# A change to a kernel

A Trainium2 kernel in raw Bass. Each change is traced through the code before it is run; then its result is given, and at the end why.

## The inputs

From the reference program:

~~~python
D_MODEL = 1024
BATCH = 1
SEQ = 256
DEPTH = 1
DEC_BATCH = 8
DEC_SEQ = 8
PAST_LEN = 2048
PAGE_SIZE = 128
MIX_WIDTH = D_MODEL
MOBA_HEADS = 8
MOBA_HEAD_DIM = 64
D_MOBA = MOBA_HEADS * MOBA_HEAD_DIM
MOBA_BLOCK = 256
MOBA_TOPK = 3
Q_BLOCK = 32
ROPE_THETA = 500000.0
ROPE_DIMS = MOBA_HEAD_DIM // 4
GLA_HEADS = 4
GLA_DK = 64
GLA_DV = 128
D_GLA_K = GLA_HEADS * GLA_DK
D_GLA = GLA_HEADS * GLA_DV
GLA_GATE_RANK = 16
GLA_GATE_NORM = 16.0
GLA_CHUNK = 64
D_FF = 2816
N_SUBLAYERS = 3
ALPHA = (2.0 * DEPTH) ** 0.25
BETA = (8.0 * DEPTH) ** -0.25
LN_EPS = 1e-5
RMS_EPS = 1e-6
MIX_COLS = (D_MOBA, D_MOBA, D_MOBA, D_GLA_K, D_GLA_K, D_GLA, D_GLA, GLA_GATE_RANK)
MIX_SPLITS = tuple(int(s) for s in np.cumsum(MIX_COLS)[:-1])
D_MIX_IN = int(sum(MIX_COLS))
kernel_name = 'hybrid_moba_gla_macaron_step'
_drawn_inputs = setup_inputs
def setup_inputs(seed: int = 0) -> dict:
    key = jax.random.key(seed)
    ks = jax.random.split(key, 21)
    n_pages = PAST_LEN // PAGE_SIZE
    n_phys = (DEC_BATCH * n_pages * 5) // 4
    def nrm(k, shape, scale):
        return jax.random.normal(k, shape, jnp.float32) * scale
    page_table = jax.random.permutation(ks[5], n_phys)[:DEC_BATCH * n_pages]
    page_table = page_table.reshape(DEC_BATCH, n_pages).astype(jnp.int32)
    return {
        'x_prompt': nrm(ks[0], (BATCH, SEQ, D_MODEL), 1.0),
        'x_sample': nrm(ks[1], (DEC_BATCH, DEC_SEQ, D_MODEL), 1.0),
        'cache_k': nrm(ks[2], (DEPTH, n_phys, PAGE_SIZE, MOBA_HEADS, MOBA_HEAD_DIM), 1.0),
        'cache_v': nrm(ks[3], (DEPTH, n_phys, PAGE_SIZE, MOBA_HEADS, MOBA_HEAD_DIM), 1.0),
        'state_gla': nrm(ks[4], (DEPTH, DEC_BATCH, GLA_HEADS, GLA_DK, GLA_DV), 1.0),
        'page_table': page_table,
        'c_prompt': nrm(ks[6], (BATCH, D_MODEL), 1.0),
        'c_sample': nrm(ks[7], (DEC_BATCH, D_MODEL), 1.0),
        'w_ada': nrm(ks[8], (DEPTH, D_MODEL, 3 * N_SUBLAYERS * D_MODEL), 0.5 * D_MODEL ** -0.5),
        'b_ada': nrm(ks[9], (DEPTH, 3 * N_SUBLAYERS * D_MODEL), 0.01),
        'ln_g': 1.0 + nrm(ks[10], (DEPTH, N_SUBLAYERS, D_MODEL), 0.01),
        'ln_b': nrm(ks[11], (DEPTH, N_SUBLAYERS, D_MODEL), 0.01),
        'w_ffn1_in': nrm(ks[12], (DEPTH, D_MODEL, 2 * D_FF), D_MODEL ** -0.5),
        'w_ffn1_out': nrm(ks[13], (DEPTH, D_FF, D_MODEL), BETA * D_FF ** -0.5),
        'w_mix_in': nrm(ks[14], (DEPTH, D_MODEL, D_MIX_IN), D_MODEL ** -0.5),
        'w_gk_up': nrm(ks[15], (DEPTH, GLA_GATE_RANK, D_GLA_K), GLA_GATE_RANK ** -0.5),
        'b_gk': nrm(ks[16], (DEPTH, D_GLA_K), 0.1),
        'gla_norm_g': 1.0 + nrm(ks[17], (DEPTH, GLA_DV), 0.01),
        'w_mix_out': nrm(ks[18], (DEPTH, MIX_WIDTH, D_MODEL), BETA * MIX_WIDTH ** -0.5),
        'w_ffn2_in': nrm(ks[19], (DEPTH, D_MODEL, 2 * D_FF), D_MODEL ** -0.5),
        'w_ffn2_out': nrm(ks[20], (DEPTH, D_FF, D_MODEL), BETA * D_FF ** -0.5),
    }
def setup_inputs(seed=0):
    import zlib
    import numpy as np
    out = dict(_drawn_inputs(seed))
    spreads = {}
    factors = {'ln_g': 3.106, 'gla_norm_g': 200.0, 'cache_v': 15.89, 'ln_b': 5.512, 'cache_k': 4.979}
    for name, (base, spread) in spreads.items():
        noise = np.random.default_rng([zlib.crc32(name.encode()), seed]).standard_normal(out[name].shape)
        drawn = base * np.exp(spread * noise) if base else spread * noise
        out[name] = __import__('jax').numpy.asarray(drawn.astype(out[name].dtype))
    for name, factor in factors.items():
        out[name] = (out[name] * factor).astype(out[name].dtype)
    return out
~~~

## The kernel

This version passes the check below. Parts that the changes do not touch are left out, as marked.

~~~python
from contextlib import ExitStack
import numpy as np
import concourse.bass as bass
from concourse import mybir
F32 = mybir.dt.float32
F32R = mybir.dt.float32r
I32 = mybir.dt.int32
ALU = mybir.AluOpType
ACT = mybir.ActivationFunctionType
X_AXIS = mybir.AxisListType.X
P = 128
D = 1024
KT = D // P
S = 256
NB, T = 8, 8
NS = NB * T
N = S + NS
TILES = [(0, P), (P, P), (S, NS)]
FF = 2816
FC = FF // P
H, HD = 8, 64
HP = H // 2
# ... lines 23 to 32 left out
NM = 9
NC = 1 + NB
ALPHA = 2.0 ** 0.25
LN_EPS, RMS_EPS = 1e-5, 1e-6
NEG = -1e30
STORED_MIX = 6
WORK = 9088
NPAIR = NB // 2
RING = 16
GROUPS = RING // 4
QR = H * T
CQ, CK, CV, CQG, CKG, CVG, CGG = 0, 4, 8, 12, 14, 16, 20
NCH = 24
SLOT = 2048
# ... lines 47 to 52 stand in the diff
        return 32
    return 32 * sum(1 for m in range(n % R, n + 1, R) if not MO <= m < MO + 2)
def is_ada(n):
    return n < F1 or (F1 <= n < O1 and (n - F1) % 2 == 1) or A2 <= n < MI
ADA_AT = {n: m for m, n in enumerate([n for n in range(END) if is_ada(n)])}
PAIR_AT = [0, 2, 1, 3] + list(range(4, 18))
WSLOTS = [n for n in range(END) if not is_ada(n)]
WPOS = {n: i for i, n in enumerate(WSLOTS)}
PARTS = [0 if is_ada(n) else 1 for n in range(END)]
def wbuf(n):
    return WPOS[n] % 2
def before_refill(n):
    return WSLOTS[WPOS[n] - 2] + 1 if WPOS[n] >= 2 else 0
def rounded(s, k):
# ... lines 67 to 69 left out
def mix_fills(k):
    fills = []
    if 3 <= k <= 6:
        fills += [("po", k - 3)]
# ... lines 74 to 94 left out
PAGE_GROUPS = [("k", 0, j, bi) for j in range(4) for bi in range(2)]
# ... lines 96 to 112 left out
for _i in range(NPAIR):
    _m = 4 * _i + 3
    FILLS += point_fills(_m) + point_fills(_m + 1)
    if _i:
        PAGE_GROUPS += [("v", _i - 1, g, 1) for g in range(4)]
        FILLS += [("pick", _i - 1)]
    FILLS += [("p", _i, q) for q in range(5)]
    for _j in range(4):
        if _i + 1 < NPAIR:
            PAGE_GROUPS += [("k", _i + 1, _j, bi) for bi in range(2)]
            FILLS += ([("own", _i + 1)] if _j == 3 else []) + key_fills(_i + 1, _j)
            FILLS += point_fills(_m + 2 + _j) if _j < 2 else []
        PAGE_GROUPS += [("v", _i, _j, 0)]
PAGE_GROUPS += [("v", NPAIR - 1, g, 1) for g in range(4)]
FILLS += [("pick", NPAIR - 1)]
GROUP_AT = {key: n for n, key in enumerate(PAGE_GROUPS)}
# ... lines 129 to 132 left out
def place_groups():
    queue, last, buf, before = [(MI + x) % R for x in range(R)] + [IN_H], {}, [], []
    for n in range(len(PAGE_GROUPS)):
# ... lines 136 to 165 left out
def shape_constants():
    p = np.arange(P)
    parts = {}
    parts["ident"] = np.eye(P)
    parts["comb"] = (np.arange(NC)[None] == p[:, None] % 32).astype(float)
    parts["mean"] = np.full((P, P), 1.0 / D)
    parts["gmean"] = np.full((P, P), 1.0 / GV)
    parts["eps"] = np.full((P, 1), LN_EPS)
# ... lines 174 to 180 left out
    parts["rot"] = rot
# ... lines 182 to 189 left out
    parts["cos"], parts["sin"] = cos, sin
# ... lines 191 to 193 left out
    parts["causal"] = np.concatenate([c1, c2], 1)
    c_, bi_, hh_, t_ = p // 32, p // 16 % 2, p // 8 % 2, p % 8
    own = np.full((P, NPAIR, NS), NEG)
    for r in range(P):
        for i in range(NPAIR):
            b = 2 * i + bi_[r]
            own[r, i, b * T:b * T + t_[r] + 1] = 0.0
    parts["own"] = own.reshape(P, -1)
    f = np.arange(4 * HD)[None]
    parts["diag"] = ((f // P == bi_[:, None]) & (f // HD % 2 == hh_[:, None])).astype(float)
    f = np.arange(HP * 2 * T)[None]
    parts["sel"] = ((f // 16 == c_[:, None]) & (f // 8 % 2 == bi_[:, None]) & (f % 8 == t_[:, None])).astype(float)
    tie = (np.arange(NBLK)[None, :] < np.arange(NBLK)[:, None]).astype(float)
    parts["tie"] = np.broadcast_to(tie.reshape(1, -1), (P, NBLK * NBLK))
    reset = np.ones((P, N))
    reset[:, [0] + [S + T * b for b in range(NB)]] = 0.0
    parts["reset"] = reset
# ... lines 211 to 214 left out
    parts["gmask"] = np.stack(masks, 1).reshape(P, -1).astype(float)
    parts["bmask"] = (np.arange(NB)[None] == q // T).astype(float)
    at, out = {}, []
    w = 0
    for name, a in parts.items():
# ... lines 220 to 223 left out
CAT, CTAB = shape_constants()
# ... lines 225 to 232 left out
def layer_kernel(nc, a, o):
    ctx = ExitStack()
    with ctx:
# ... lines 236 to 240 left out
        def C(name, rows=P):
            lo, hi = CAT[name]
            return cst[0:rows, lo:hi]
        with ExitStack() as weights:
            raw = sb("raw", [P, R, SLOT], F32, weights)
            wh = sb("wh", [P, 2, SLOT], F32R, weights)
            wl = sb("wl", [P, 2, SLOT], F32R, weights)
        ring = sb("ring", [P, RING, 512])
        kT = sb("kT", [P, 2, HP, 512])
        prob = sb("prob", [P, PAST])
        PT = sb("PT", [P, NPAGE, P])
        X = sb("X", [P, KT, N])
        Z = sb("Z", [P, KT, N])
# ... lines 254 to 256 left out
        Hh = sb("Hh", [P, KT, N], F32R)
        Hl = sb("Hl", [P, KT, N], F32R)
# ... lines 259 to 273 left out
        Qz = sb("Qz", [P, NB, HP, 32])
        knew = sb("knew", [P, HP, NS])
        vnew = sb("vnew", [P, H * HD])
        with ExitStack() as ffn:
            Gh = sb("Gh", [P, FC, N], F32R, ffn)
            Gl = sb("Gl", [P, FC, N], F32R, ffn)
        with ExitStack() as ends:
            sq = sb("sq", [P, 2, 2, N], F32, ends)
            xn = sb("xn", [P, 3, D], F32, ends)
            crow = sb("crow", [NC, D], F32, ends)
            csig = sb("csig", [NC, D], F32, ends)
            prow = sb("prow", [NPRM, P], F32, ends)
            scaled = sb("scaled", [P, KT, N], F32, ends)
        with ExitStack() as mixer:
            M = sb("M", [P, NCH, N], F32, mixer)
            W = sb("W", [P, WORK], F32, mixer)
            small = sb("small", [P, 192], F32, mixer)
        B = [ctx.enter_context(nc.psum_tensor(f"B{i}", [P, 512], F32)) for i in range(8)]
        OB = 2
        def split_view(t, n, kind):
            v = t[:, wbuf(n), :]
            if kind == "ffn_in":
                return v.rearrange("p (a k f) -> p a k f", a=2, k=KT)
            if kind == "wide":
                return v.rearrange("p (k f) -> p k f", k=KT)
            if kind == "ffn_out":
                return v[:, 0:11 * P].rearrange("p (k f) -> p k f", k=11)
            raise ValueError(kind)
        def raw_view(n):
            if n == MO:
                return M[:, :, :].rearrange("p c n -> p (c n)")[:, 0:SLOT]
            return W[:, 0:SLOT] if n == MO + 1 else raw[:, n % R, :]
        def landing(n):
            return landed_mo[n - MO] if MO <= n < MO + 2 else landed[n % R]
        def page_at(b, j):
            if b == IN_H:
                half = (pages_h, pages_l)[j // 2][:, HP:KT, :].rearrange("p c n -> p (c n)")
                return half[:, 512 * (j % 2):512 * (j % 2) + 512]
# ... lines 312 to 348 left out
        own_mask = C("own").rearrange("p (i s) -> p i s", i=NPAIR)
# ... lines 350 to 355 left out
        used = sem("used")
# ... lines 357 to 362 left out
        out_read = sem("out_read")
# ... lines 364 to 376 left out
        go_sq, go_r, go_o, go_hi, go_done = sem("go_sq"), sem("go_r"), sem("go_o"), sem("go_hi"), sem("go_done")
# ... lines 378 to 398 left out
        class At:
            def __init__(self, n0=0, i=0, step=0):
                self.n0, self.i = n0 + i * step, None
            def __call__(self, f, off=0):
                return f(self.n0 + off)
# ... lines 404 to 407 left out
        def _(sp):
# ... lines 409 to 412 left out
            mix_out = a["w_mix_out"].rearrange("(k p) f -> p k f", p=P)
            def wait_used(n):
                kind, i, g, bi = PAGE_GROUPS[n]
# ... lines 416 to 419 left out
            def wait_free(t):
                n = t.n0
                if n == MO:
                    wait_used(LAST_GROUP[IN_M])
                elif n == MO + 1:
                    wait_used(LAST_GROUP[IN_W])
                elif MO + 2 <= n < F2 + 2:
                    wait_used(LAST_GROUP[n % R])
                elif n >= R and is_ada(n - R):
                    sp.wait_ge(used, n - R + 1)
                elif n >= R:
                    sp.wait_ge(lo_ready, t(split_through, -R))
            def load_wide(t, src, c):
                c = c if isinstance(c, int) else sp.snap(c)
                dst = raw_view(t.n0).rearrange("p (k f) -> p k f", k=KT)
                wait_free(t)
                for ks in (slice(0, 4), slice(4, 8)):
                    sp.dma_start(dst[:, ks, :], src[:, ks, bass.ds(c, 256)]).then_inc(landing(t.n0), 16)
            def load_ada(n):
                turn, half = divmod(ADA_AT[n], 2)
                pair = PAIR_AT[turn]
                dst = raw[:, n % R, :].rearrange("p (k f) -> p k f", k=4)
                wait_free(At(n))
                for x in range(2):
                    sp.dma_start(dst[:, 2 * x:2 * x + 2, :],
                                 ada[:, 4 * half + 2 * x:4 * half + 2 * x + 2, 512 * pair:512 * pair + 512]
                                 ).then_inc(landed[n % R], 16)
            def load_ffn_in(t, src, c):
                c = c if isinstance(c, int) else sp.snap(c)
                dst = raw[:, t.n0 % R, :].rearrange("p (a k f) -> p a k f", a=2, k=KT)
                wait_free(t)
                for h in range(2):
                    sp.dma_start(dst[:, h, :, :], src[:, :, h, bass.ds(c, P)]).then_inc(landed[t.n0 % R], 16)
            def load_ffn_out(t, src, half, c):
                c = c if isinstance(c, int) else sp.snap(c)
                dst = raw[:, t.n0 % R, 0:11 * P].rearrange("p (k f) -> p k f", k=11)
                wait_free(t)
                for lo, hi in ((0, 6), (6, 11)):
                    sp.dma_start(dst[:, lo:hi, :], src[:, 11 * half + lo:11 * half + hi, bass.ds(c, P)]
                                 ).then_inc(landed[t.n0 % R], 16)
            def load_pages(n):
                kind, i, g, bi = PAGE_GROUPS[n]
# ... lines 462 to 467 left out
                if GROUP_BEFORE[n] is not None:
                    wait_used(GROUP_BEFORE[n])
                elif b == IN_H:
                    sp.wait_ge(used, MI + 12)
                elif b == IN_M:
                    sp.wait_ge(tp_filled, FILL_AT[("po", 3)] + 1)
# ... lines 474 to 492 left out
                    load_ffn_in(At(F1 + 2 * j, i, 4), ffn_in[0], i * 256 + P * j)
                    load_ada(F1 + 4 * i + 2 * j + 1)
                if i == 1:
                    sp.dma_start(cst[:, EARLY:], a["ctab"][:, EARLY:]).then_inc(s_cst, 16)
                    sp.dma_start(wrg[:, :, :], a["w_mix_in"][:, MIX - RANK:MIX].rearrange("(k p) f -> p k f", p=P)
                                 ).then_inc(s_gla, 16)
                    sp.dma_start(wgk[:, :], a["w_gk_up"]).then_inc(s_gla, 16)
                    sp.dma_start(pages[:, :], a["page_table"]).then_inc(s_pg, 16)
            for i in range(4):
                for j in range(4):
                    load_ffn_out(At(O1 + j, i, 4), ffn_out[0], j % 2, i * 256 + P * (j // 2))
            for k in range(6):
                load_ada(A2 + k)
            for n in range(12):
# ... lines 507 to 515 stand in the diff
            for k in range(2):
                load_ffn_in(At(F2 + k), ffn_in[1], P * k)
            for i in range(5):
                for j in range(4):
                    load_ffn_in(At(F2 + 2 + j, i, 4), ffn_in[1], i * 512 + P * (2 + j))
            for i in range(4):
                for j in range(4):
                    load_ffn_out(At(O2 + j, i, 4), ffn_out[1], j % 2, i * 256 + P * (j // 2))
            for n, (half, t) in enumerate(Y_GROUPS):
                t0, tn = TILES[t]
                if n in Y_ON_ACT:
                    sp.wait_ge(y_act, y_copies(n, True))
                else:
                    sp.wait_ge(y_dve, y_copies(n, False))
                fs = slice(512 * half, 512 * half + 512)
                dst = o["y_prompt"][t0:t0 + tn, fs] if t < 2 else o["y_sample"][:, fs]
                sp.dma_start(dst, xn[0:tn, t, fs]).then_inc(y_stored, 16)
# ... lines 533 to 535 left out
        def _(pe):
            ident = C("ident")
            def wait_high(t):
                pe.wait_ge(hi_ready, t(split_through))
            def wait_low(t):
                pe.wait_ge(lo_ready, t(split_through))
            def product(out, t, high, low, xh, xl, start, stop, low_waited):
# ... lines 543 to 548 left out
                for k, w in enumerate(low):
                    m = pe.matmul(out, w, xh[k], start=False, stop=stop and k == last)
                return m
            def first_slot(t, kind, b0, s):
                vh, vl = split_view(wh, t.n0, kind), split_view(wl, t.n0, kind)
# ... lines 554 to 556 left out
                for h in range(2):
                    for k in range(KT):
# ... lines 559 to 561 left out
                        pe.matmul(B[b0 + h][:, 0:N], part(vh, h, k), Hh[:, k, :], start=(k == 0), stop=False)
                        pe.matmul(B[b0 + h][:, 0:N], part(vh, h, k), Hl[:, k, :], start=False, stop=False)
                wait_low(t)
                for h in range(2):
                    for k in range(KT):
                        m = pe.matmul(B[b0 + h][:, 0:N], part(vl, h, k), Hh[:, k, :], start=False, stop=(k == KT - 1))
                m.then_inc(used, 1)
            def pair_slot(t, kind, b0):
                vh, vl = split_view(wh, t.n0, kind), split_view(wl, t.n0, kind)
                wait_high(t)
                xh, xl = [Hh[:, k, :] for k in range(KT)], [Hl[:, k, :] for k in range(KT)]
                for h in range(2):
                    if kind == "ffn_in":
                        high, low = [vh[:, h, k, :] for k in range(KT)], [vl[:, h, k, :] for k in range(KT)]
                    else:
# ... lines 577 to 582 stand in the diff
                wait_high(t)
                ks = range(11 * half, 11 * half + 11)
                product(B[bank][:, 0:N], t, [vh[:, k, :] for k in range(11)], [vl[:, k, :] for k in range(11)],
                        [Gh[:, k, :] for k in ks], [Gl[:, k, :] for k in ks],
                        half == 0, half == 1, False).then_inc(used, 1)
            def ada_slot(n):
                pair, half = divmod(ADA_AT[n], 2)
                v = raw[:, n % R, :].rearrange("p (k f) -> p k f", k=4)
                if half == 0 and pair >= 2:
                    pe.wait_ge(ada_row, pair - 1)
                pe.wait_ge(landed[n % R], landed_need(n))
                for k in range(4):
                    m = pe.matmul(B[4 + pair % 2][32 * k:32 * k + 32, :], cpk[:, 4 * half + k, :], v[:, k, :],
                                  start=(half == 0), stop=(half == 1))
                m.then_inc(used, 1)
# ... lines 598 to 604 left out
            def hidden_out(base, read):
                for i in range(4):
                    for j in range(4):
                        if j % 2 == 0:
                            pe.wait_ge(out_read, i * 2 + (read + j // 2 - 1))
# ... lines 610 to 629 left out
            def x_tile(k):
                if k == 2:
                    pe.wait_ge(out_read, 1)
# ... lines 633 to 660 left out
            for i in range(11):
                for j in range(2):
                    pe.wait_ge(out_read, i * 2 + (READ["F1"] + j - 1))
                    if i == 0 and j == 0:
                        first_slot(At(F1), "ffn_in", 0, 0)
                    else:
                        pair_slot(At(F1 + 4 * i + 2 * j), "ffn_in", 2 * j)
# ... lines 668 to 672 left out
            hidden_out(O1, READ["O1"])
# ... lines 674 to 683 left out
            pe.wait_ge(out_read, READ["MI"])
            def turn_bank(key):
                n, m = FILL_AT[key], BEFORE[FILL_AT[key]]
                if m is not None:
# ... lines 688 to 694 left out
            def wait_dve(key):
                pe.wait_ge(tp_dve, dve_through(FILL_AT[key]))
# ... lines 697 to 700 left out
            def turn_keys(i, j, bi):
                at = wait_pages(("k", i, j, bi))
                for p in range(4):
                    bank = turn_bank(("k", i, j, bi, p))
                    for c in range(HP):
                        m = pe.transpose(bank[:, c * P:(c + 1) * P], at[p][:, c * P:(c + 1) * P], ident)
                    m.then_inc(tp_filled, 1)
            def scores(i, j):
                if 4 * i + j >= 2:
                    pe.wait_ge(s_act, 4 * i + j - 1)
                for bi in range(2):
                    wait_act(("k", i, j, bi, 3))
                    wait_dve(("k", i, j, bi, 3))
                    for c in range(HP):
# ... lines 715 to 717 left out
            def own_scores(i):
                bank = turn_bank(("own", i))
                for bi in range(2):
                    for c in range(HP):
# ... lines 722 to 735 left out
            def values(i, bi, g):
# ... lines 737 to 745 left out
                for p in range(4):
                    for c in range(HP):
# ... lines 748 to 750 left out
                if g == 3:
                    wait_dve(("p", i, 4))
                    for c in range(HP):
# ... lines 754 to 756 left out
            def pick_heads(i):
                bank = turn_bank(("pick", i))
                pe.wait_ge(om_ready, i + 1)
                for bi in range(2):
                    m = pe.matmul(bank[:, 0:HP * 2 * T], om[:, bi * P:(bi + 1) * P], C("sel"), start=(bi == 0),
                                  stop=(bi == 1))
                m.then_inc(tp_filled, 1)
            def prompt_scores(h):
                bank = turn_bank(("ps", h))
                rows = slice(HD * (h % 2), HD * (h % 2) + HD)
# ... lines 767 to 775 left out
            def prompt_values(c):
                bank = turn_bank(("po", c))
                wait_act(("pt", 2 * c + 1))
                for hh in range(2):
                    o_ = bank[HD * hh:HD * hh + HD, :]
                    vs, pT = slice((2 * c + hh) * HD, (2 * c + hh + 1) * HD), ppT[hh]
# ... lines 782 to 785 left out
            def level(lv):
# ... lines 787 to 789 left out
                for t in tiles:
                    t0 = TILES[t][0]
                    i0 = t0 if lv < 5 else P
                    for h in range(GH):
                        rows = slice(GK * (h % 2), GK * (h % 2) + GK)
# ... lines 795 to 799 left out
                if lv == 0:
                    banks = [turn_bank(("ga2", odd)) for odd in range(2)]
                    for h in range(GH):
                        rows = slice(GK * (h % 2), GK * (h % 2) + GK)
# ... lines 804 to 807 left out
            def gla_out(h):
# ... lines 809 to 812 left out
                rows, c, vs = slice(GK * (h % 2), GK * (h % 2) + GK), h // 2, slice(h * GV, (h + 1) * GV)
# ... lines 814 to 817 left out
                for b in range(NB):
                    bs = slice(S + T * b, S + T * (b + 1))
# ... lines 820 to 837 left out
            def state_prompt():
                bank = turn_bank(("sp",))
                wait_act(("kd", 0))
                for c in range(GP):
                    cs = slice(c * 256, (c + 1) * 256)
# ... lines 843 to 846 left out
            def state_sample(b):
                bank = turn_bank(("ss", b))
                pe.wait_ge(km_ready, b + 1)
                for c in range(GP):
                    cs = slice(c * 256, (c + 1) * 256)
# ... lines 852 to 879 left out
            def gates():
# ... lines 881 to 883 left out
                for k in range(KT):
                    pe.matmul(rg[0:RANK, 0:N], wrgh[:, k, :], Hh[:, k, :], start=(k == 0), stop=False)
                    pe.matmul(rg[0:RANK, 0:N], wrgh[:, k, :], Hl[:, k, :], start=False, stop=False)
                    m = pe.matmul(rg[0:RANK, 0:N], wrgl[:, k, :], Hh[:, k, :], start=False, stop=(k == KT - 1))
# ... lines 888 to 894 left out
            def rotate(c):
                pe.wait_ge(out_read, READ["MI"] + c // 2 + 1)
# ... lines 897 to 904 left out
            def gap(n):
# ... lines 906 to 917 left out
                if n == 8:
                    pe.wait_ge(out_read, READ["MI"] + 8)
                    turn_back("nv", CV)
                if n == 10:
                    pe.wait_ge(out_read, READ["MI"] + 10)
                    turn_back("nvg", CVG)
            first_slot(At(MI), "wide", 0, 1)
            gap(0)
            for n in range(1, 12):
                pe.wait_ge(out_read, READ["MI"] + n - 1)
                pair_slot(At(MI + n), "wide", 2 * (n % 2))
                gap(n)
            pe.wait_ge(out_read, READ["MI"] + 12)
# ... lines 931 to 951 left out
            scores(0, 3)
            for i in range(NPAIR):
                m0 = 4 * i + 3
                point(m0)
                if i:
                    for g in range(4):
                        values(i - 1, 1, g)
                point(m0 + 1)
                if i:
                    pick_heads(i - 1)
                turn_probs(i)
                for j in range(4):
                    if i + 1 < NPAIR:
                        if j == 3:
# ... lines 966 to 985 stand in the diff
            pe.wait_ge(out_read, READ["F2"])
            first_slot(At(F2), "ffn_in", 0, 2)
            pair_slot(At(F2 + 1), "ffn_in", 2)
            for i in range(5):
                for j in range(4):
                    pe.wait_ge(out_read, i * 4 + (READ["F2"] + j + 1))
                    pair_slot(At(F2 + 2 + j, i, 4), "ffn_in", 2 * (j % 2))
            pe.wait_ge(g_ready, 2 * FC)
            hidden_out(O2, READ["O2"])
            norm_mean(2)
            norm_var(2)
            keep_busy(B[2], 6)
            for n, (half, t) in enumerate(Y_GROUPS):
# ... lines 999 to 1005 left out
        def _(act):
# ... lines 1007 to 1009 left out
            def high(t):
                n = t.n0
                act.wait_ge(landing(n), landed_need(n))
                if before_refill(n):
                    act.wait_ge(used, before_refill(n))
                act_(wh[:, wbuf(n), :], raw_view(n)).then_inc(hi_ready, 1)
            def round_input(s, lo=0, hi=KT):
                src = scaled if s else Z
                act.wait_ge(hs_ready, s + 1 + (1 if s or lo else 0))
                act_(Hh[:, lo:hi, S:N], src[:, lo:hi, S:N]).then_inc(hh_ready, 1)
                for k in range(lo, hi):
                    act.wait_ge(h_ready, KT * s + k + 1)
                    if s:
                        act_(Hh[:, k, 0:S], src[:, k, 0:S], ACT.Identity, bias=mod[:, 3 * s * KT + k, 0:1]
                             ).then_inc(hh_ready, 1)
                    else:
                        act_(Hh[:, k, 0:S], src[:, k, 0:S]).then_inc(hh_ready, 1)
# ... lines 1027 to 1043 left out
            def ada_rows(pair, last):
                act.wait_ge(used, last + 1)
# ... lines 1046 to 1061 left out
            for i in range(11):
                for j in range(2):
                    act.wait_ge(used, F1 + 4 * i + 2 * j + 1)
                    act.wait_ge(out_read, i * 2 + (READ["F1"] + j - 1))
# ... lines 1066 to 1083 left out
            def keys_act(i, j, bi):
                for p in range(4):
                    key = ("k", i, j, bi, p)
                    if on_act(key):
# ... lines 1088 to 1090 left out
                        else:
                            act.wait_ge(used, MI + 12)
                        act_(kT[:, bi, :, p * P:(p + 1) * P], tb(key).rearrange("p (c s) -> p c s", c=HP)
# ... lines 1094 to 1099 left out
            def exps(i, lo, hi):
                if lo == 0:
# ... lines 1102 to 1106 left out
                for n in range(lo, hi):
# ... lines 1108 to 1117 left out
            def out_high(i):
                wait_fill(("pick", i))
                act_(Hh[:, 0:HP, S + 2 * T * i:S + 2 * T * (i + 1)],
                     tb(("pick", i))[:, 0:HP * 2 * T].rearrange("p (c s) -> p c s", c=HP)).then_inc(o_hi, 1)
# ... lines 1122 to 1127 left out
            def prompt_high(c):
                wait_fill(("po", c))
                act_(Hh[:, c, 0:S], tb(("po", c))[:, 0:S]).then_inc(po_hi, 1)
            def prompt_turned(h):
                wait_fill(("pt", h))
                if h >= 2:
                    wait_fill(("po", h // 2 - 1))
# ... lines 1135 to 1143 left out
            def mix(k):
# ... lines 1145 to 1176 left out
                if k == 18:
                    act.wait_ge(go_o, 1)
                    act.wait_ge(v_used, v_index(2, 0, 3) + 1)
                    act_(Hh[:, HP:KT, :].rearrange("p c n -> p (c n)"), gtmp).then_inc(go_hi, 1)
            def turned_back(name, dst):
                for t, (_, tn) in enumerate(TILES):
# ... lines 1183 to 1185 left out
                    act_(dst[0:tn, t, :], tb((name, t))[0:tn, :]).then_inc(tp_act, 1)
            for n in range(12):
                act.wait_ge(used, MI + n + 1)
                c, b0 = 2 * MI_TILES[n], 2 * (n % 2)
                if n < 10:
                    act_(M[:, c, :], B[b0][:, 0:N]).then_inc(act_step, 1)
                    step.k += 1
                    act_(M[:, c + 1, :], B[b0 + 1][:, 0:N]).then_inc(out_read, 1)
# ... lines 1194 to 1206 left out
                if n == 4:
                    act.wait_ge(roped, 4)
                    act.wait_ge(q_zero, 1)
                    for hh in range(2):
                        for bi in range(2):
                            rows = slice(HD * hh, HD * hh + HD)
                            act_(Qz[rows, :, :, :].rearrange("p (i two) c s -> p two i c s", two=2
                                                             )[:, bi, :, :, 16 * bi + T * hh:16 * bi + T * hh + T],
                                 M[rows, CQ:CQ + HP, S:N].rearrange("p c (i two t) -> p two i c t", two=2, t=T)[:, bi]
                                 ).then_inc(q_ready, 1)
                if n == 5:
                    act.wait_ge(roped, 8)
                    act_(knew[:, :, :], M[:, CK:CK + HP, S:N]).then_inc(new_ready, 1)
# ... lines 1220 to 1252 left out
            for i in range(NPAIR):
# ... lines 1254 to 1260 left out
                if i + 1 < NPAIR:
# ... lines 1262 to 1267 left out
            act.wait_ge(s_out, 8 * NPAIR)
            high(At(MO))
            high(At(MO + 1))
            out_high(NPAIR - 1)
            for k in range(4):
                high(At(MO + k + 2))
# ... lines 1274 to 1276 left out
            for k in range(2):
                act.wait_ge(used, F2 + k + 1)
                act_(sg[:, k, :], B[2 * k][:, 0:N], ACT.Sigmoid).then_inc(sig_ready, 1)
                high(At(F2 + k + 2))
            for i in range(5):
                for j in range(4):
                    act.wait_ge(used, At(F2 + 2 + j, i, 4)(lambda m: m + 1))
                    act.wait_ge(out_read, i * 4 + (READ["F2"] + j + 1))
# ... lines 1285 to 1295 left out
                b = PRM_AT["ln_b"] + 2 * KT + k
                act_(X[:, k, :], X[:, k, :], ACT.Identity, bias=prmT[:, b:b + 1]).then_inc(x_final, 1)
            for n in Y_ON_ACT:
                half, t = Y_GROUPS[n]
                tn = TILES[t][1]
                act.wait_ge(y_T, n + 1)
                act_(xn[0:tn, t, 512 * half:512 * (half + 1)], Y_BANKS[n][0:tn, :]).then_inc(y_act, 1)
        @block.vector
        def _(dve):
            step = Steps(dve, dve_step)
            def f32(v):
                return v.bitcast(F32)
            def low(t):
                n = t.n0
                dve.wait_ge(hi_ready, t(split_through))
                if before_refill(n):
                    dve.wait_ge(used, before_refill(n))
                dve.tensor_tensor(wl[:, wbuf(n), :], raw_view(n), f32(wh[:, wbuf(n), :]), ALU.subtract
                                  ).then_inc(lo_ready, 1)
            def add_bias(bank, col, lo, hi):
                src = B[bank][:, col:col + NC * (hi - lo)].rearrange("p (m c) -> p m c", c=NC)
                bias = prmT[:, lo:hi].unsqueeze(2).broadcast_to([P, hi - lo, NC])
                step(dve.tensor_tensor(mod[:, lo:hi, :], src, bias, ALU.add))
            def scale_vec(m):
                v = mod[:, m * KT:(m + 1) * KT, :]
                step(dve.tensor_scalar(v, v, 1.0, None, ALU.add))
            def gate_vec(m, w):
                v = mod[:, m * KT:(m + 1) * KT, :]
                step(dve.tensor_scalar(v, v, 1.0, w, ALU.add, ALU.mult))
            def samples(m):
                return mod[:, m * KT:(m + 1) * KT, 1:NC].unsqueeze(3).broadcast_to([P, KT, NB, T])
            def fuse_affine(s):
                sc, sh = mod[:, (3 * s + 1) * KT:(3 * s + 2) * KT, :], mod[:, 3 * s * KT:(3 * s + 1) * KT, :]
                lo = (s - 1) * KT
                g, b = [prmT[:, PRM_AT[name] + lo:PRM_AT[name] + lo + KT].unsqueeze(2).broadcast_to([P, KT, NC])
# ... lines 1331 to 1334 left out
            def modulate(s, lo=0, hi=KT):
                dst = scaled if s else Z
                ds = dst[:, lo:hi, S:N].rearrange("p k (b t) -> p k b t", b=NB)
                src = (Z if s else X)[:, lo:hi, S:N]
                if s:
                    r = rstd[:, S:N].unsqueeze(1).broadcast_to([P, KT, NS])
                    step(dve.tensor_tensor(dst[:, :, S:N], src, r, ALU.mult))
                    src = dst[:, :, S:N]
                step(dve.tensor_tensor(ds, src.rearrange("p k (b t) -> p k b t", b=NB), samples(3 * s + 1)[:, lo:hi],
                                       ALU.mult))
                dve.tensor_tensor(ds, ds, samples(3 * s)[:, lo:hi], ALU.add).then_inc(hs_ready, 1)
                def prompt(k):
                    sc = mod[:, (3 * s + 1) * KT + k, 0:1]
                    if s:
                        m = dve.scalar_tensor_tensor(out=dst[:, k, 0:S], in0=Z[:, k, 0:S], scalar=sc, in1=rstd[:, 0:S],
                                                     op0=ALU.mult, op1=ALU.mult)
                    else:
                        m = dve.tensor_scalar(dst[:, k, 0:S], X[:, k, 0:S], sc, mod[:, k, 0:1], ALU.mult, ALU.add)
                    m.then_inc(h_ready, 1)
                def rest(k):
                    dve.wait_ge(hh_ready, rounded(s, k))
                    hh = f32(Hh[:, k, 0:S])
                    if s:
                        m = dve.scalar_tensor_tensor(out=Hl[:, k, 0:S], in0=dst[:, k, 0:S],
                                                     scalar=mod[:, 3 * s * KT + k, 0:1], in1=hh, op0=ALU.add,
                                                     op1=ALU.subtract)
                    else:
                        m = dve.tensor_tensor(Hl[:, k, 0:S], dst[:, k, 0:S], hh, ALU.subtract)
                    m.then_inc(hl_ready, 1)
                prompt(lo)
                prompt(lo + 1)
                dve.wait_ge(hs_ready, s + 1 + (1 if s or lo else 0))
                dve.wait_ge(hh_ready, rounded(s, lo) - 1)
                dve.tensor_tensor(Hl[:, lo:hi, S:N], dst[:, lo:hi, S:N], f32(Hh[:, lo:hi, S:N]), ALU.subtract
                                  ).then_inc(hl_ready, 1)
                for k in range(lo, hi):
                    dve.wait_ge(h_ready, KT * s + k + 1)
                    rest(k)
                    if k + 2 < hi:
# ... lines 1374 to 1379 left out
            def residual(k, bank, g, last, done):
                one = lambda v: v.rearrange("p o n -> p (o n)")
                if isinstance(k, int):
                    zk, xk = Z[:, k, :], X[:, k, :]
                    gp, gs = mod[:, g * KT + k, 0:1], mod[:, g * KT + k, 1:NC]
                else:
                    zk, xk = one(Z[:, bass.ds(k, 1), :]), one(X[:, bass.ds(k, 1), :])
                    gp = one(mod[:, bass.ds(k + g * KT, 1), 0:1])
                    gs = one(mod[:, bass.ds(k + g * KT, 1), 1:NC])
                step(dve.tensor_scalar(zk[:, 0:S], bank[:, 0:S], gp, None, ALU.mult))
                m = dve.tensor_tensor(zk[:, S:N].rearrange("p (b t) -> p b t", b=NB),
                                      bank[:, S:N].rearrange("p (b t) -> p b t", b=NB),
                                      gs.unsqueeze(2).broadcast_to([P, NB, T]), ALU.mult)
                if last:
                    m.then_inc(out_read, 1)
                    dve.wait_ge(out_read, done)
                else:
                    step(m)
                dve.scalar_tensor_tensor(out=zk, in0=xk, scalar=ALPHA, in1=zk, op0=ALU.mult, op1=ALU.add
                                         ).then_inc(z_ready, 1)
            def norm(s, between=lambda: None):
                two = lambda v: v.unsqueeze(1).broadcast_to([P, 2, N])
                dve.wait_ge(mean_ready, s + 1)
                for j in range(4):
                    zj = Z[:, 2 * j:2 * j + 2, :]
                    dve.tensor_tensor(zj, zj, two(MEAN), ALU.subtract).then_inc(d_ready, 1)
# ... lines 1406 to 1409 left out
            def hidden(k, j, read):
                step(dve.tensor_tensor(hf[:, j, :], sg[:, j, :], B[2 * j][:, 0:N], ALU.mult))
                dve.tensor_tensor(hf[:, j, :], hf[:, j, :], B[2 * j + 1][:, 0:N], ALU.mult).then_inc(out_read, 1)
                dve.wait_ge(out_read, read)
                if isinstance(k, int):
                    gh, gl = Gh[:, k, :], Gl[:, k, :]
                else:
                    gh, gl = [v[:, bass.ds(k, 1), :].rearrange("p o n -> p (o n)") for v in (Gh, Gl)]
                step(dve.tensor_copy(gh, hf[:, j, :]))
                dve.tensor_tensor(gl, hf[:, j, :], f32(gh), ALU.subtract).then_inc(g_ready, 1)
# ... lines 1420 to 1422 left out
            dve.tensor_copy(prmT[:, :], B[1][:, 0:NPRM]).then_inc(out_read, 1)
            dve.wait_ge(out_read, 1)
            for lo, hi in ((0, KT // 2), (KT // 2, KT)):
                dve.wait_ge(ada_comb, 4 if lo else 2)
                add_bias(7 if lo else 6, NC * lo, lo, hi)
                add_bias(7 if lo else 6, NC * (KT + lo), KT + lo, KT + hi)
                scale = mod[:, KT + lo:KT + hi, :]
                step(dve.tensor_scalar(scale, scale, 1.0, None, ALU.add))
                dve.wait_ge(x_copied, hi)
                modulate(0, lo, hi)
            low(At(F1))
            low(At(F1 + 2))
            for i in range(11):
                for j in range(2):
                    dve.wait_ge(sig_ready, i * 2 + (j + 1))
                    hidden(i * 2 + j, j, i * 2 + (READ["F1"] + j + 1))
                    low(At(F1 + 2 * j + 4 if 2 * i + j < 20 else O1 + j, i if 2 * i + j < 20 else 0, 4))
# ... lines 1440 to 1447 left out
            dve.tensor_tensor(wrgl[:, :, :], wrg[:, :, :], f32(wrgh[:, :, :]), ALU.subtract).then_inc(rg_lo, 1)
            for i in range(4):
                for j in range(4):
                    if j % 2:
                        dve.wait_ge(used, At(O1 + j, i, 4)(lambda m: m + 1))
                        residual(i * 2 + j // 2, B[j // 2], 2, True, i * 2 + (READ["O1"] + j // 2 + 1))
                    if 4 * i + j < 14:
                        low(At(O1 + j + 2, i, 4))
            norm(0)
            modulate(1)
            low(At(MI))
            low(At(MI + 1))
# ... lines 1460 to 1469 left out
            def keys_dve(i, j, bi):
                for p in range(4):
                    key = ("k", i, j, bi, p)
                    if not on_act(key):
# ... lines 1474 to 1476 left out
                        dve.tensor_copy(kT[:, bi, :, p * P:(p + 1) * P], tb(key).rearrange("p (c s) -> p c s", c=HP)
# ... lines 1478 to 1484 left out
            def own(i):
                n = FILL_AT[("own", i)]
                wait_fill(("own", i))
                dst = prob_own[:, 0:NS]
                dve.tensor_tensor(dst, tb(("own", i))[:, 0:NS], own_mask[:, i, :], ALU.add).then_inc(tp_dve, 1)
                dve.wait_ge(tp_dve, dve_through(n))
                dve.tensor_reduce(bmax[:, NBLK:NBLK + 1], dst, X_AXIS, ALU.max).then_inc(own_ready, 1)
# ... lines 1492 to 1515 left out
            def probs_dve(i, q):
# ... lines 1517 to 1519 left out
                if q < 4:
                    dst, src = PT[:, 4 * q:4 * q + 4, :], tb(("p", i, q)).rearrange("p (k s) -> p k s", k=4)
                else:
                    dst, src = PT_own, tb(("p", i, q))[:, 0:P]
                dve.tensor_copy(dst, src).then_inc(tp_dve, 1)
# ... lines 1525 to 1531 left out
            def out_low(i):
                dve.wait_ge(o_hi, i + 1)
                ts = slice(S + 2 * T * i, S + 2 * T * (i + 1))
                dve.tensor_tensor(Hl[:, 0:HP, ts], tb(("pick", i))[:, 0:HP * 2 * T].rearrange("p (c s) -> p c s", c=HP),
                                  f32(Hh[:, 0:HP, ts]), ALU.subtract).then_inc(tp_dve, 1)
# ... lines 1537 to 1555 left out
            def prompt_low(c):
                dve.wait_ge(po_hi, c + 1)
                dve.tensor_tensor(Hl[:, c, 0:S], tb(("po", c))[:, 0:S], f32(Hh[:, c, 0:S]), ALU.subtract
                                  ).then_inc(tp_dve, 1)
            PS = GK ** -0.5
            def level_diff(lv):
# ... lines 1562 to 1569 left out
                m = dve.tensor_tensor(v[0], v[1], ref, ALU.subtract)
# ... lines 1571 to 1585 left out
            def level_masks(lv):
                mk = gmask[:, lv, :].unsqueeze(1).unsqueeze(1).broadcast_to([P, 2, GP, P])
                dst = att[:, 0:2, :, :]
                for odd in range(2):
# ... lines 1590 to 1592 left out
                    to = (masked if lv else dst).rearrange("p t (h two) i -> p two t h i", two=2)[:, odd]
# ... lines 1594 to 1604 left out
                else:
                    dve.tensor_tensor(dst, dst, masked, ALU.add).then_inc(att_ready, 1)
# ... lines 1607 to 1624 left out
            def state_new(b):
                wait_fill(("ss", b))
                src = tb(("ss", b)).rearrange("p (c h v) -> p c h v", c=GP, h=2)
                for h in range(2):
                    rows = slice(GK * h, GK * h + GK)
# ... lines 1630 to 1634 left out
            def mix(k):
# ... lines 1636 to 1643 left out
                if k == 12:
                    wait_fill(("po", 3))
# ... lines 1646 to 1648 left out
                    step(dve.tensor_tensor(tD[:, :, 0:S], bb[:, :, 0:S], bb[:, :, S - 1:S].broadcast_to([P, 2, S]),
                                           ALU.subtract))
                    bs = bb[:, :, S:N].rearrange("p c (b t) -> p c b t", b=NB)
                    dve.tensor_tensor(tD[:, :, S:N].rearrange("p c (b t) -> p c b t", b=NB), bs,
                                      bs[:, :, :, T - 1:T].broadcast_to([P, 2, NB, T]), ALU.subtract).then_inc(kd_diff, 1)
# ... lines 1654 to 1676 left out
                if k == 19:
                    dve.wait_ge(go_hi, 1)
                    dve.tensor_tensor(Hl[:, HP:KT, :].rearrange("p c n -> p (c n)"), gtmp,
                                      f32(Hh[:, HP:KT, :]).rearrange("p c n -> p (c n)"), ALU.subtract
                                      ).then_inc(go_done, 1)
# ... lines 1682 to 1697 left out
            def gates_out():
                dve.wait_ge(g_ln, 1)
                step(dve.tensor_scalar(tD[:, :, :], tD[:, :, :], 0.0, None, ALU.min))
                step(dve.tensor_tensor(tD[:, :, :], tD[:, :, :], tQ[:, :, :], ALU.subtract))
                for c in range(GP):
                    step(dve.tensor_tensor_scan(bb[:, c, :], C("reset"), tD[:, c, :], 0.0, ALU.mult, ALU.add))
            for n in range(12):
# ... lines 1705 to 1711 left out
                if n < 10:
                    low(At(MI + n + 2))
                else:
                    for h in range(2):
# ... lines 1716 to 1718 left out
                        if h:
                            m.then_inc(out_read, 1)
                            dve.wait_ge(out_read, READ["MI"] + n + 1)
# ... lines 1722 to 1729 left out
                if n == 5:
                    dve.wait_ge(out_read, READ["MI"] + 6)
# ... lines 1732 to 1753 left out
            for i in range(NPAIR):
# ... lines 1755 to 1762 left out
                    out_low(i - 1)
                probs_dve(i, 0)
                probs_dve(i, 1)
                totals(i)
                probs_dve(i, 4)
                if i + 1 < NPAIR:
                    for j in range(4):
                        if j == 3:
                            own(i + 1)
                        keys_dve(i + 1, j, 0)
                        keys_dve(i + 1, j, 1)
                        if j < 2:
                            point(m0 + 2 + j)
# ... lines 1776 to 1789 stand in the diff
            modulate(2)
            for k in range(2):
                dve.wait_ge(sig_ready, FC + k + 1)
                hidden(k, k, READ["F2"] + k + 1)
                low(At(F2 + k + 2))
            for i in range(5):
                for j in range(4):
                    dve.wait_ge(sig_ready, i * 4 + (FC + 3 + j))
                    hidden(i * 4 + (2 + j), j % 2, i * 4 + (READ["F2"] + 3 + j))
                    low(At(F2 + 4 + j, i, 4))
                    if i < 2:
                        stream(1, 4 * i + j)
            for i in range(3):
                for j in range(4):
                    if j % 2:
                        dve.wait_ge(used, At(O2 + j, i, 4)(lambda m: m + 1))
                        residual(i * 2 + j // 2, B[j // 2], 8, True, i * 2 + (READ["O2"] + j // 2 + 1))
                    low(At(O2 + j + 2, i, 4))
            low(At(O2 + 14))
            dve.wait_ge(used, O2 + 14)
            residual(6, B[0], 8, True, READ["O2"] + 7)
            low(At(O2 + 15))
            dve.wait_ge(used, O2 + 16)
            residual(7, B[1], 8, True, READ["O2"] + 8)
# ... lines 1814 to 1896 left out
~~~

## The check

Each version is built for the chip and then run in the instruction-level simulator with its race detector on. The run must end, and the outputs must be finite and agree with the reference within bounds. A version can fail by a data race, a semaphore race, a deadlock, NaN or inf, wrong values, a read of memory that it has not written, or a refusal by the build. The simulator fills memory that was never written with NaN and refuses most reads of bytes that still belong to an earlier tile.

## Change 1, to the kernel above

~~~diff
--- before.py
+++ after.py
@@ -47,6 +47,8 @@
 R = 4
 A1, F1, O1, A2, MI, MO, F2, O2, END = 0, 8, 52, 68, 74, 86, 90, 112, 128
 MI_TILES = [0, 1, 2, 3, 6, 7, 4, 5, 8, 9, 10, 11]
+EARLY_SLOT = (2, 1)
+MO_BANKS = [0, 3, 5, 0]
 READ = {"F1": 1, "O1": 23, "MI": 31, "MO": 43, "F2": 47, "O2": 69}
 def landed_need(n):
     if MO <= n < MO + 2:
@@ -507,9 +509,9 @@
                 load_wide(At(MI + n), mix_in, 256 * MI_TILES[n])
             sp.wait_ge(s_pg, 16)
             for n in range(len(PAGE_GROUPS)):
-                if n in (len(PAGE_GROUPS) - 4, len(PAGE_GROUPS) - 2):
-                    k = 0 if n == len(PAGE_GROUPS) - 4 else 1
-                    load_wide(At(MO + k), mix_out, 256 * k)
+                for k in range(2):
+                    if n == len(PAGE_GROUPS) - 8 + 3 * k:
+                        load_wide(At(MO + k), mix_out, 256 * k)
                 load_pages(n)
             for k in range(2, 4):
                 load_wide(At(MO + k), mix_out, 256 * k)
@@ -577,6 +579,31 @@
                         fs = slice(h * P, (h + 1) * P)
                         high, low = [vh[:, k, fs] for k in range(KT)], [vl[:, k, fs] for k in range(KT)]
                     m = product(B[b0 + h][:, 0:N], t, high, low, xh, xl, True, True, h == 1)
+                m.then_inc(used, 1)
+            def early_slot(k):
+                t = At(MO + k)
+                vh, vl = split_view(wh, t.n0, "wide"), split_view(wl, t.n0, "wide")
+                parts = [(c, 0, N) for c in range(HP, KT)] + [(c, 0, S) for c in range(HP)]
+                wait_high(t)
+                for h in range(2):
+                    for c, lo, hi in parts:
+                        out, w = B[MO_BANKS[k] + h][:, lo:hi], vh[:, c, h * P:(h + 1) * P]
+                        pe.matmul(out, w, Hh[:, c, lo:hi], start=(c == HP), stop=False)
+                        pe.matmul(out, w, Hl[:, c, lo:hi], start=False, stop=False)
+                wait_low(t)
+                for h in range(2):
+                    for c, lo, hi in parts:
+                        pe.matmul(B[MO_BANKS[k] + h][:, lo:hi], vl[:, c, h * P:(h + 1) * P], Hh[:, c, lo:hi],
+                                  start=False, stop=False)
+            def late_slot(k):
+                t = At(MO + k)
+                vh, vl = split_view(wh, t.n0, "wide"), split_view(wl, t.n0, "wide")
+                for h in range(2):
+                    out, fs = B[MO_BANKS[k] + h][:, S:N], slice(h * P, (h + 1) * P)
+                    for c in range(HP):
+                        pe.matmul(out, vh[:, c, fs], Hh[:, c, S:N], start=False, stop=False)
+                        pe.matmul(out, vh[:, c, fs], Hl[:, c, S:N], start=False, stop=False)
+                        m = pe.matmul(out, vl[:, c, fs], Hh[:, c, S:N], start=False, stop=(c == HP - 1))
                 m.then_inc(used, 1)
             def hidden_slot(t, half, bank):
                 vh, vl = split_view(wh, t.n0, "ffn_out"), split_view(wl, t.n0, "ffn_out")
@@ -966,20 +993,26 @@
                             own_scores(i + 1)
                         turn_keys(i + 1, j, 0)
                         turn_keys(i + 1, j, 1)
+                    if i == NPAIR - 1 and j == EARLY_SLOT[0]:
+                        pe.wait_ge(go_done, 1)
+                        wait_dve(("po", HP - 1))
+                        early_slot(0)
                     values(i, 0, j)
                     if i + 1 < NPAIR:
                         if j < 2:
                             point(m0 + 2 + j)
                         scores(i + 1, j)
             for g in range(4):
+                if g == EARLY_SLOT[1]:
+                    early_slot(1)
                 values(NPAIR - 1, 1, g)
             pick_heads(NPAIR - 1)
-            pe.wait_ge(go_done, 1)
             wait_dve(("pick", NPAIR - 1))
-            for k in range(4):
-                if k >= 2:
-                    pe.wait_ge(out_read, READ["MO"] + k - 1)
-                pair_slot(At(MO + k), "wide", 2 * (k % 2))
+            late_slot(0)
+            late_slot(1)
+            pair_slot(At(MO + 2), "wide", MO_BANKS[2])
+            pe.wait_ge(out_read, READ["MO"] + 1)
+            pair_slot(At(MO + 3), "wide", MO_BANKS[3])
             norm_mean(1)
             norm_var(1)
             keep_busy(B[2], 12)
@@ -1776,14 +1809,14 @@
                         if j < 3:
                             block_values(i + 1, j)
             low(At(MO))
+            low(At(MO + 1))
             own_heads(NPAIR - 1)
             out_low(NPAIR - 1)
-            low(At(MO + 1))
             dve.wait_ge(stored, STORED_MIX * 16)
             for k in range(4):
                 dve.wait_ge(used, MO + k + 1)
-                residual(2 * k, B[2 * (k % 2)], 5, False, None)
-                residual(2 * k + 1, B[2 * (k % 2) + 1], 5, True, READ["MO"] + k + 1)
+                residual(2 * k, B[MO_BANKS[k]], 5, False, None)
+                residual(2 * k + 1, B[MO_BANKS[k] + 1], 5, True, READ["MO"] + k + 1)
                 if k < 3:
                     low(At(MO + k + 2))
             norm(1, lambda: low(At(F2 + 1)))
~~~

### Trace

1. Hunks in order.
- Constants `EARLY_SLOT = (2, 1)` and `MO_BANKS = [0, 3, 5, 0]`.
- SP: the load of MO (into M) moves from before group len-4 to before len-8. The load of MO+1 (into W) moves from before len-2 to before len-5.
- PE: new `early_slot` and `late_slot` on wh, wl, Hh, Hl and banks 0, 1 and 3, 4.
- PE order: early slot 0 goes before `values(3,0,2)`, early slot 1 before `values(3,1,1)`, the late slots after the last pick. MO+2 goes to banks 5, 6 and MO+3 to 0, 1. `go_done` is awaited earlier.
- DVE: `low(At(MO + 1))` moves before `own_heads`; the residuals read `MO_BANKS`.

2. SP loads. The tail of `PAGE_GROUPS` for pair 3 is ("v",2,g,1) at len-12..len-9, ("v",3,j,0) at len-8..len-5 and ("v",3,g,1) at len-4..len-1. The loop gives n = len-8 for k=0 and len-5 for k=1, each reached once. Could SP wait for the use of a group it has not yet issued? `wait_used(LAST_GROUP[IN_M])` needs the last M group at len-9 or below, and the W one at len-6 or below. `place_groups` is left out, so these numbers cannot be read off. If the W group were as late as len-6, its use is `values(3,0,2)`. That follows early slot 0, which needs only MO, and precedes early slot 1, so no cycle arises there.

3. M and W as landing places. MO writes 2048 floats of M, chunks 0 to 6.4, where Q and K sat. Page groups go to M only after `("po", 3)` has been filled, and MO waits for the last of them. `Qz` and `knew` are copies made in the projection loop. The W view is handled through its own last group in the same way. Nothing printed reads the old contents later.

4. Weight rounding ahead of early slot 0. ACT runs `act.wait_ge(s_out, 8 * NPAIR)`, then `high(At(MO))`, `high(At(MO + 1))`, then `out_high(3)`. Does s_out count something that PE produces after the early slot? Value use has its own semaphore, `v_used`, with `v_index`. The lines that increment s_out are left out. Eight per pair fits the eight key blocks of a pair's scores or exponentials, and those precede `turn_probs(3)`, hence also early slot 0. It also fits eight value groups, which would deadlock. The name `v_used` speaks against that, without closing it.

5. Refill conditions. `before_refill(MO)` is MI+11 and `before_refill(MO+1)` is MI+12, both met after the projections. DVE `low(MO)` and `low(MO+1)` follow its pair loop and precede `own_heads(3)`, which needs the last values. With `low(MO+1)` left behind `own_heads` and `out_low`, early slot 1 would have waited for ever. The move removes that cycle. ACT likewise rounds both before waiting for the last pick.

6. Input of early slot 0. For c = 4..7 it reads Hh and Hl over all N. Those are written by ACT `mix(18)` and DVE `mix(19)`, and the latter increments `go_done`, now awaited just before. ACT's step needs `v_used >= v_index(2,0,3)+1`, met in iteration i=2, so PE can reach it. For c = 0..3 only columns 0:256 are read. They are written by `prompt_high` and `prompt_low`, and `wait_dve(("po", HP - 1))` covers the last low part, which itself waited for `po_hi`. `out_high` and `out_low` write columns from S on in chunks 0..3, disjoint from these reads.

7. Accumulation. Per h the first part is (4, 0, N) with `start=(c == HP)`: the bank's bits are cleared once and all 320 columns are written. The Hl product and chunks 5, 6, 7 add over 320, then chunks 0..3 over 0:256. The low weights add over the same parts. The late slot adds vh·Hh, vh·Hl and vl·Hh for chunks 0..3 on S:N with start false. Every column thus receives eight chunks times three products, as `product` gave. Columns 0:S never receive a stop. The Trainium skill's page PSUM — Partial Sum Buffer says that last_mm has no observable effect on hardware and that hardware allows a synchronised read of a partial sum, so values are not harmed there.

8. Do other groups disturb banks 0, 1 between early and late? After early slot 0 PE runs value groups and the pick. `OB = 2`, and the `diag` and `om` widths of 256 columns fit one output bank, though the body of `values` is left out. The last scores, (3,3), come in iteration i=2, and their readers precede `turn_probs(3)`.

9. Banks 3, 4. The turn banks are not printed. The last fills are ("p",3,0..4) and ("pick",3). `values` at g = 3 runs `wait_dve(("p", i, 4))`, reached at `values(3,0,3)`, before early slot 1, so the DVE reads of probability turns are over. The pick is filled between early 1 and late 1; if its bank were 3 or 4, its `start=(bi == 0)` would clear the bank's bits in the middle of the sums. `turn_bank` is hidden, so this remains open.

10. Banks 5, 6 for MO+2. PE passes `wait_dve(("pick", NPAIR - 1))` first, so ACT's and DVE's reads of the pick bank are finished, since `out_low` waits for `o_hi`. Whatever turn bank held the pick is free.

11. Late slots. Hh and Hl columns S:N of chunks 0..3 are complete after the same wait: DVE made the earlier pairs' parts in order, each behind `o_hi`. The late slots carry no weight wait, but the early ones passed `wait_high` and `wait_low`. wh and wl cannot be refilled, because `high(MO+2)` needs `used >= MO+1`, which only late slot 0 gives, and `high(MO+3)` needs late slot 1.

12. Counts. `early_slot` increments nothing. late 0 brings used to MO+1, late 1 to MO+2, the pair slots to MO+3 and MO+4. DVE waits for `MO + k + 1` before reading 0/1, 3/4, 5/6, 0/1, matching the writers. The second use of 0, 1 waits for `out_read >= READ["MO"] + 1`, incremented by the last read of B1; the B0 reads went through `step` before it. MO+2 needs no `out_read`, as its banks are new. `low(MO+2)` follows the k=0 residuals, before DVE waits for MO+3: no cycle.

13. `norm_mean(1)` follows `pair_slot(MO + 3)` on PE. Could its bank be 4, 5 or 6, still unread by the k=1 or k=2 residual? With the former banks 0..3 the mean could sit anywhere in 4..7. Its body and MEAN are left out, so a second bank risk stays open. The choice of 3 and 5, leaving 2 and 7 alone, is consistent with a mean in 7, but does not prove it. The variance follows `d_ready`, after all residuals.

14. Operands. The new matmuls use F32R pairs of 128 rows and at most 320 columns, inside one bank. `MO_BANKS[k] + h` reaches at most 6. No SBUF is added.

15. Weighing. No printed line shows a fault. The open risks are the bank of the last pick, the mean's bank, the last M and W groups, and the meaning of s_out. The riskiest new access is the early read of Hh and Hl, closed by `pe.wait_ge(go_done, 1)` with `wait_dve(("po", HP - 1))`. The forecast is that the version passes; if not, a bank overlap or a cycle through the moved loads comes first.

Verdict before the run: it passes the check (chance of passing: 70 in 100).

### Result

The version read memory that it had not written, or went out of bounds.

~~~text
RuntimeError: Attempt to read data for sbuf tensor PT (id: 13) accessed memory that's potentially conflicting with
  - wl (line 239, 
~~~

## Trying a fix

A read of PT met bytes last written as wl; the text is cut after "line 239". The stack `weights` closes before ring, kT, prob and PT are allocated, so they reuse its bytes. Per partition ring's 8192 floats match raw, kT's 4096 match wh, and prob (likely 2048) and PT (likely 16 × 128) match the halves of wl. `WPOS[MO]` is 22 + 16 + 12 = 50, so MO takes half 0 and MO+1 half 1, which is PT. The moved `low(At(MO + 1))` writes there while `values` still needs PT. Early slot 1 demands that write before `values(3,1,1)`, so moving the DVE line alone would deadlock. The repair writes and uses low MO+1 after the last values. Splitting the slot keeps its high products early; half 0 overlays only finished prob.

~~~diff
--- before.py
+++ after.py
@@ -591,4 +591,8 @@
                         pe.matmul(out, w, Hh[:, c, lo:hi], start=(c == HP), stop=False)
                         pe.matmul(out, w, Hl[:, c, lo:hi], start=False, stop=False)
+            def early_low(k):
+                t = At(MO + k)
+                vl = split_view(wl, t.n0, "wide")
+                parts = [(c, 0, N) for c in range(HP, KT)] + [(c, 0, S) for c in range(HP)]
                 wait_low(t)
                 for h in range(2):
@@ -998,4 +1002,5 @@
                         wait_dve(("po", HP - 1))
                         early_slot(0)
+                        early_low(0)
                     values(i, 0, j)
                     if i + 1 < NPAIR:
@@ -1008,4 +1013,5 @@
                 values(NPAIR - 1, 1, g)
             pick_heads(NPAIR - 1)
+            early_low(1)
             wait_dve(("pick", NPAIR - 1))
             late_slot(0)
@@ -1810,7 +1816,7 @@
                             block_values(i + 1, j)
             low(At(MO))
-            low(At(MO + 1))
             own_heads(NPAIR - 1)
             out_low(NPAIR - 1)
+            low(At(MO + 1))
             dve.wait_ge(stored, STORED_MIX * 16)
             for k in range(4):
~~~

DVE again writes the PT half of wl only after `out_low`, which follows the final pick and so every read of PT. PE fills the pick before it waits for that write, so no cycle arises. The high half lies over kT, whose scores are over. All products and counts stay. The main risk is hidden: the pick or mean bank may overlap banks 3 to 6, which the first fault could have masked. Chance of passing: 77 in 100.

The patched version passed the check.

The run confirms that the patched version passes; it was not run on a chip. The patch cures the fault: `low(At(MO + 1))` follows `out_low(NPAIR - 1)` again. It gives up the overlap of that subtraction and of slot 1's low products with the values and the last pick; slot 0 and slot 1's high products stay early. The `prob` and `PT` sizes, and that the bodies of `values` and `own_heads` give this order, were guesses at left-out lines. No run tested a hunk alone.

## Why change 1 failed

Tensors of a closed allocation scope can share bytes with those allocated after it, so a write to one must be ordered after the last read of the other. In `low` the waits cover `hi_ready` and `used`, not the reads of `PT`. Before the change the place of the line protected them: `out_low(NPAIR - 1)` waits for `o_hi`, hence for the last pick, which PE fills after its last values.

The rule comes from the message and the code's aliasing. On a chip the weight residuals would replace probabilities and give wrong values (not run).

The trace in hindsight. Step 5 fell short. It said of `low(At(MO + 1))` behind `own_heads` that "The move removes that cycle", and did not ask what else the old place protected. It took `before_refill(MO+1)`, met at `used` MI+12, as the whole condition, but that count guards only the earlier weights in the slot, not its other tenant. The cycle was real; the patch avoids it on PE, by taking slot 1's low products later.

Step 3 examined M and W as landing places, and step 11 asked only whether a later weight could refill `wh` and `wl`. No step asked which tensors share their bytes. Step 15 then said that "No printed line shows a fault" and named the early read of `Hh` and `Hl` as the riskiest new access; the moved write to `wl` was the fault. The printed `with ExitStack() as weights:` and the four allocations after it were the lines to check.

The bank risks left open in steps 9 and 13 were not established as faults. The patched version keeps the same banks and passed the simulator.

To carry over. When a write into a buffer from a closed allocation scope is moved earlier, work out in bytes which later tensor shares its slot. Then check that some wait orders the write after that tensor's last read, since a refill count may guard only the buffer's own users.
